# A change to a kernel

A Trainium2 kernel in raw Bass. Each change is traced through the code before it is run; then its result is given, and at the end why.

## The inputs

From the reference program:

~~~python
D_MODEL = 1024
BATCH = 1
SEQ = 256
DEPTH = 2
HEAD_DIM = 64
GROUP_WIDTH = D_MODEL // 2
GROUP_HEADS = GROUP_WIDTH // HEAD_DIM
RW_HEADS = GROUP_HEADS
RW_DIM = GROUP_WIDTH
DECAY_LORA = 64
AAA_LORA = 64
GATE_LORA = 128
RW_GN_EPS = 64e-5
MLA_HEADS = GROUP_HEADS
MLA_NOPE = HEAD_DIM
MLA_ROPE = HEAD_DIM // 2
MLA_V = HEAD_DIM
MLA_Q_RANK = D_MODEL // 4
MLA_KV_RANK = D_MODEL // 8
FOX_HEADS = GROUP_HEADS
FOX_DIM = GROUP_WIDTH
MOBA_HEADS = GROUP_HEADS
MOBA_DIM = GROUP_WIDTH
MOBA_BLOCK = 256
MOBA_TOPK = 3
MOBA_Q_CHUNK = 32
Q_BLOCK = 128
ROPE_THETA = 10000.0
NORM_EPS = 1e-6
D_FF = 256 * ((8 * D_MODEL // 3 + 255) // 256)
N_EXPERTS = 8
TOP_K = 2
D_EXPERT = 7 * D_MODEL // 2
RW_SIZES = (RW_DIM, RW_DIM, RW_DIM, DECAY_LORA, AAA_LORA, GATE_LORA)
RW_COLS = sum(RW_SIZES)
MLA_SIZES = (MLA_Q_RANK, MLA_KV_RANK, MLA_ROPE)
IN0_COLS = RW_COLS + sum(MLA_SIZES)
FOX_SIZES = (FOX_DIM, FOX_DIM, FOX_DIM, FOX_HEADS)
FOX_COLS = sum(FOX_SIZES)
D_MIX = D_MODEL
def setup_inputs(seed=0):
    out = dict(first_inputs(seed))
    for name, value in second_inputs(seed + 1).items():
        if name != "x":
            out[name + "_2"] = value
    return out
def setup_inputs(seed=0):
    import zlib
    import numpy as np
    out = dict(_drawn_inputs(seed))
    spreads = {}
    factors = {'rw_lnx_b_0': 2.743,
     'mla_qnorm_0': 2.702,
     'norm_gain_2': 4.323,
     'conv_b_2': 3.519,
     'gate_a_b_2': 35.868,
     'gate_x_b_2': 26.529}
    for name, (base, spread) in spreads.items():
        noise = np.random.default_rng([zlib.crc32(name.encode()), seed]).standard_normal(out[name].shape)
        drawn = base * np.exp(spread * noise) if base else spread * noise
        out[name] = __import__('jax').numpy.asarray(drawn.astype(out[name].dtype))
    for name, factor in factors.items():
        out[name] = (out[name] * factor).astype(out[name].dtype)
    return out
~~~

## The kernel

This version passes the check below. Parts that the changes do not touch are left out, as marked.

~~~python
from contextlib import ExitStack
import numpy as np
import concourse.bass as bass
from concourse import mybir
F32 = mybir.dt.float32
F32R = mybir.dt.float32r
BF16 = mybir.dt.bfloat16
I32 = mybir.dt.int32
ALU = mybir.AluOpType
ACT = mybir.ActivationFunctionType
AX_X = mybir.AxisListType.X
P = 128
T = 256
# ... lines 14 to 19 left out
GC = GW // P
E = 8
RING = 5
# ... lines 23 to 25 left out
N_IN0, N_OUT, N_FFN, N_IN1 = 9, 4, 33, 12
# ... lines 27 to 31 left out
N_EARLY = N_IN0 + N_OUT + N_FFN + N_IN1 + N_OUT
N_MOE = E * MOE_SLOTS
N_IN2 = 14
N_LATE = 2 * (N_IN2 + N_OUT)
# ... lines 36 to 43 left out
def rope_table(n_rot, theta, period, first=0):
    half = n_rot // 2
    inv = np.float32(theta) ** (-np.arange(0, n_rot, 2, dtype=np.float32) / np.float32(n_rot))
    ang = np.arange(T, dtype=np.float32)[None, :] * inv[:, None].astype(np.float32)
    cos, sin = np.ones((P, T), np.float32), np.zeros((P, T), np.float32)
    for f in range(P):
        if 0 <= f % period - first < n_rot:
            row = (f % period - first) % half
            cos[f], sin[f] = np.cos(ang[row]), np.sin(ang[row])
    return cos, sin
def rope_partner(n_rot, period, first=0):
    perm, half = np.zeros((P, P), np.float32), n_rot // 2
    for o in range(P):
        r = o % period - first
        if 0 <= r < half:
            perm[o + half, o] = -1.0
        elif half <= r < n_rot:
            perm[o - half, o] = 1.0
    return perm
def shape_constants():
    i, j = np.arange(P)[:, None], np.arange(P)[None, :]
    c = {}
    c["ident"] = (i == j)
    c["ones"] = np.ones((P, P))
    c["same_head"] = (i // HD == j // HD)
    c["centre"] = (i == j) - (i // HD == j // HD) / HD
    c["heads"] = np.concatenate([np.arange(NH)[None, :] == 2 * n + i // HD for n in range(GC)], 1)
    c["of_head"] = (np.arange(GC * P)[None, :] // HD == i) * 1.0
    strict, incl = (i < j), (i <= j)
    c["mask4"] = np.concatenate([strict, incl, strict, incl], 1)
    c["level1"] = (i == j + 1) & (i % 2 == 1)
    for m in (1,) + LEVELS:
        c[f"levelT{m}"] = (i // (2 * m) == j // (2 * m)) & (i // m < j // m)
    t, s = np.arange(T)[:, None], np.arange(T)[None, :]
    causal = np.where(s <= t, 0.0, NEG)
    gap = t - s
    count = ((gap >= 0) & (gap <= 128)) * 1.0 + ((gap >= 0) & (gap % 4 == 0)) + ((gap >= 0) & (gap % 16 == 0))
    dil = np.where(count > 0, np.log(np.maximum(count, 1)), NEG)
    for name, m in (("causal", causal), ("dilated", dil)):
        c[name] = np.concatenate([m[:P, :P], m[P:, :]], 1)
    stick = np.concatenate([strict, np.ones((P, P)), strict], 1)
    c["stick01"] = stick
    c["stick_add"] = np.where(stick > 0, 0.0, NEG)
    c["neg_tail"] = -1.0 * (i >= j)
    c["neg_ones"] = -np.ones((P, P))
    c["slot_iota"] = np.broadcast_to(np.arange(P), (P, P))
    lower = (np.arange(E)[None, :] < np.arange(E)[:, None]) * 1.0
    c["lower"] = np.broadcast_to(lower.reshape(1, E * E), (P, E * E))
# ... lines 92 to 98 stand in the diff
    qnorm=2, kvnorm=1, wa2=GW, g2=GW, wuq=2 * NH * P, wukv=NH * P + GW,
    foxbf=1, wf=DC * NH, router=DC * E, convw=2 * 2 * 4, convb=4, gab=4, gxb=4, lam=4,
    gaw=2 * 2 * P, gxw=2 * 2 * P)
def program(nc, x_dram, const_dram, param_dram, w_dram, out_dram, const_at):
    ctx = ExitStack()
    with ctx:
        def sb(name, cols, dt=F32):
            return ctx.enter_context(nc.sbuf_tensor(name, [P, cols], dt))
        def sem(name):
            return ctx.enter_context(nc.semaphore(name))
        with nc.sbuf_tensor("weight_ring", [P, DEEP * SLOT], F32) as ring:
            pass
        with ExitStack() as over:
            over.enter_context(nc.sbuf_tensor("ring_start", [P, 3 * SLOT], F32))
            scratch_b = over.enter_context(nc.sbuf_tensor("rwkv_scratch", [P, 7168], F32))
        with ExitStack() as over:
            pair_low = [over.enter_context(nc.sbuf_tensor(f"moe_pair_low{i}", [P, 2 * SLOT], F32R)) for i in range(PAIRS)]
            down_low = [over.enter_context(nc.sbuf_tensor("moe_down_low0", [P, SLOT], F32R))]
        split_ring = [sb(f"split_ring{i}", SLOT, F32R) for i in range(DEEP)]
        whi = split_ring[RING:]
        with nc.sbuf_tensor("attention_qk", [P, 2 * NH * T], F32) as mla_qk:
            pass
        uhi_ = sb("operand_high", DC * T, F32R)
        ulo_ = sb("operand_low", DC * T, F32R)
        hT_ = sb("hT", DC * T)
        with nc.sbuf_tensor("moe_down_high0", [P, SLOT], F32R) as down_high0:
            pass
        with nc.sbuf_tensor("late_y_low", [P, DC * T], F32R) as ylo_:
            pass
        yc_ = sb("ycat", DC * T)
        with ExitStack() as over:
            yhi = over.enter_context(nc.sbuf_tensor("expert_out_high", [P, D], F32R))
            ylo = over.enter_context(nc.sbuf_tensor("expert_out_low", [P, D], F32R))
        with nc.sbuf_tensor("late_y_high", [P, DC * T], F32R) as yhi_:
            pass
        sq_ = sb("squares", DC * T)
        cst = sb("constants", const_dram.shape[1])
        par_at, at = {}, 0
# ... lines 137 to 150 left out
        ARENA = 15872
        with nc.sbuf_tensor("arena", [P, ARENA], F32) as arena:
# ... lines 153 to 161 left out
        down_raw = [ring[:, 6 * SLOT:7 * SLOT], arena[:, ARENA - SLOT:ARENA]]
# ... lines 163 to 186 left out
        class Arena:
            def __init__(self, start=0):
                self.at = start
            def take(self, n):
# ... lines 191 to 193 left out
                return arena[:, a:a + n]
        def chunks(ap, c):
            return ap.rearrange("p (c t) -> p c t", c=c)
        banks = [ctx.enter_context(nc.psum_tensor(f"bank{i}", [P, 512], F32)) for i in range(8)]
        x_landed = sem("residual_landed")
        loaded = sem("inputs_loaded")
        tables_loaded = sem("tables_loaded")
        stored = sem("output_stored")
        landed = [sem(f"weights_landed{i}") for i in range(RING)]
        gate_landed, up_landed = [[sem(f"moe_{k}_landed{i}") for i in range(PAIRS)] for k in ("gate", "up")]
        down_landed = [sem(f"moe_down_landed{i}") for i in range(3)]
        late_landed = {i: sem(f"late_weights_landed{i}") for i in (4, 5, 6, 2, 3)}
        high = [sem("weights_high_ready"), sem("late_weights_high_ready")]
        split = [sem("weights_split"), sem("late_weights_split")]
        moe_high_ready, moe_split = sem("moe_weights_high_ready"), sem("moe_weights_split")
        flag_ready = sem("expert_passes_known")
        names = ("std_ready", "h_ready", "y_ready",
# ... lines 211 to 215 left out
                 "mla_sq", "mla_std", "mla_q", "mla_kv", "rope_in", "rope_done",
# ... lines 217 to 224 left out
        S = {n: sem(n) for n in names}
        class Channel:
            def __init__(self, which, filled, freed):
                self.which, self.filled, self.freed, self.np, self.nc = which, filled, freed, 0, 0
            def claim(self, pe, ahead=0):
                n = self.np + ahead
                if n >= len(self.which):
                    pe.wait_ge(self.freed, n - len(self.which) + 1)
                return banks[self.which[n % len(self.which)]]
# ... lines 234 to 237 left out
            def take(self, eng):
                eng.wait_ge(self.filled, self.nc + 1)
                return banks[self.which[self.nc % len(self.which)]]
# ... lines 241 to 244 left out
        A = Channel((0, 1, 6, 7), sem("psum_for_scalar"), sem("scalar_read_psum"))
        V = Channel((2, 3, 4, 5), sem("psum_for_vector"), sem("vector_read_psum"))
# ... lines 247 to 249 left out
            def own(self, ins):
                self.n += 1
                ins.then_inc(self.chain, 1)
                self.eng.wait_ge(self.chain, self.n)
            def lone(self, ins):
                self.n += 1
                ins.then_inc(self.chain, 1)
            def settle(self):
                self.eng.wait_ge(self.chain, self.n)
            def say(self, ins, name):
                self.said[name] = self.said.get(name, 0) + 1
                ins.then_inc(S[name], 1)
            def wait_said(self, name):
                self.eng.wait_ge(S[name], self.said[name])
# ... lines 264 to 268 left out
        rw_rk = chunks(ar.take(2 * GC * T), 2 * GC)
        rw_dl = chunks(ar.take(2 * T), 2)
# ... lines 271 to 274 left out
        rw_v = chunks(ar.take(GC * T), GC)
        g_ = chunks(ar.take(GC * T), GC)
# ... lines 277 to 280 left out
        logd = chunks(ar.take(GC * T), GC)
        iclr = chunks(ar.take(GC * T), GC)
        cs = chunks(ar.take(GC * T), GC)
        csx = chunks(ar.take(GC * T), GC)
# ... lines 285 to 292 left out
        qh = chunks(mla_qk[:, 0:NH * T], NH)
        kh = chunks(mla_qk[:, NH * T:2 * NH * T], NH)
        qlat = chunks(yc_[:, 0:2 * T], 2)
        kvl, kpe = yc_[:, 2 * T:3 * T], yc_[:, 3 * T:4 * T]
        att_area = arena[:, ARENA - (NL + 4) * 384:ARENA]
# ... lines 298 to 300 left out
        before = Arena(ARENA - (NL + 4) * 384)
# ... lines 302 to 308 left out
        Bs = chunks(scratch_b[:, 4096:5120], GC)
        Ks = chunks(scratch_b[:, 5120:6144], GC)
        Btok = mla_qk[:, 0:GW]
        Ktok = mla_qk[:, GW:2 * GW]
        gn_sq = arena[:, DECAYS:DECAYS + 2 * GW]
# ... lines 314 to 316 left out
        k2 = chunks(sq_[:, 0:GC * T], GC)
        bon = chunks(sq_[:, GC * T:2 * GC * T], GC)
        E1, E2, E3 = cs, csx, logd
        kk = chunks(scratch_b[:, 0:GC * T], GC)
        AT0, AT1 = arena[:, DECAYS:DECAYS + NH * 512], arena[:, 0:NH * 512]
        AT = [x.rearrange("p (h q s) -> p h q s", h=NH, q=4) for x in (AT0, AT1)]
        Dm, DmT, Gm = [chunks(arena[:, LEVEL + i * NH * P:LEVEL + (i + 1) * NH * P], NH) for i in range(3)]
        CTm = [chunks(scratch_b[:, i * NH * P:(i + 1) * NH * P], NH) for i in range(2)]
# ... lines 325 to 331 left out
        fq = chunks(a1.take(GC * T), GC)
        fk = chunks(a1.take(GC * T), GC)
        fv = a1.take(TT * GW).rearrange("p (a n) -> p a n", a=TT)
        mq = chunks(a1.take(GC * T), GC)
        mk = chunks(a1.take(GC * T), GC)
        mv = a1.take(TT * GW).rearrange("p (a n) -> p a n", a=TT)
        inv2 = a1.take(T)
        fz, fe, fl, fd, fnd = [a1.take(T) for _ in range(5)]
        r1a, r1b = att_area[:, 0:2 * T], att_area[:, 2 * T:4 * T]
        am = Arena()
        ttok = am.take(TT * D).rearrange("p (a n) -> p a n", a=TT)
        lg = am.take(TT * E)
        big = am.take(TT * E * E)
        big2 = am.take(TT * E * E)
        rank, selm, ex, comb, posm = [am.take(TT * E) for _ in range(5)]
        cnt = am.take(E)
        table = am.take((2 * E + 1) * 4).rearrange("p (e k) -> p e k", e=2 * E + 1)
        cur = am.take(4)
        m0, den = am.take(TT), am.take(TT)
        mcnt = am.take(2)
        oh = am.take(TT * P).rearrange("p (a s) -> p a s", a=TT)
        gslot = am.take(2)
        sigb = [am.take(2 * T) for _ in range(2)]
        hf = [am.take(2 * T) for _ in range(2)]
        inv1 = am.take(T)
        xg = chunks(mla_qk[:, 0:DC * T], DC)
        assert am.at <= ARENA - 4 * SLOT - 4 * 512 - T
        ah = Arena()
        hq = chunks(ah.take(GC * T), GC)
        hk = chunks(ah.take(GC * T), GC)
        hv = ah.take(TT * GW).rearrange("p (a n) -> p a n", a=TT)
        gate = chunks(ah.take(DC * T), DC)
        cq, ck = [chunks(ah.take(2 * T), 2) for _ in range(2)]
        cv = ah.take(TT * T).rearrange("p (a n) -> p a n", a=TT)
        LRU = ah.at
        bx = chunks(ah.take(2 * T), 2)
        xc = chunks(ah.take(2 * T), 2)
        lr, li, lt = [chunks(ah.take(2 * T), 2) for _ in range(3)]
        la, lu, lq = lr, li, bx
        zl, zb = [ah.take(4 * 384).rearrange("p (h n) -> p h n", h=4) for _ in range(2)]
        zw = zb
        LOGITS = ah.at
        late_Lg = [ah.take(384) for _ in range(NH)]
# ... lines 375 to 381 stand in the diff
        late_gain, late_root = tiny[:, 168:176], tiny[:, 176:184]
        stick_col = tiny[:, 184:186]
        cos_late, sin_late = yc_[:, 0:T], yc_[:, T:2 * T]
        nmx = tiny[:, 80:96].rearrange("p (n k) -> p n k", k=2)
        zsum = tiny[:, 96:112].rearrange("p (n k) -> p n k", k=2)
        rz = tiny[:, 112:128].rearrange("p (n k) -> p n k", k=2)
        LATE_ORDER = (8, 10, 11, 0, 1, 2, 3, 12, 4, 5, 9, 13, 6, 7) + tuple(range(N_IN2, N_IN2 + N_OUT))
        consumed = {}
        done = {}
        def place(n, late=0):
            return (4, 5, 6, 2, 3)[n % RING] if late else (n + 1) % RING
        def raw_slot(i):
            return ring[:, i * SLOT:(i + 1) * SLOT]
        moe_order = [("gate", 0), ("up", 0), ("gate", 1), ("up", 1)]
        for q in range(QN):
            moe_order += [("down", q - 1)] * (q >= 1) + [("gate", q + 2), ("up", q + 2)] * (q + 2 < QN)
        moe_order.append(("down", QN - 1))
        moe_at = {x: n for n, x in enumerate(moe_order)}
        FIRST, BEFORE = 2, 4
        def early_row(n):
            if n < N_IN0:
                return IN0_ORDER[n]
            at = N_IN0 + N_OUT + N_FFN
            return at + IN1_ORDER[n - at] if at <= n < at + N_IN1 else n
        def both(x):
            return x.rearrange("p (j t) -> p j t", j=2)
        def twice(x):
            return x.rearrange("p (o t) -> p o t", o=1).broadcast_to([P, 2, T])
        def moe_row(kind, q):
            e, j = divmod(q, MOE_STEPS)
            at = {"gate": max(3 * j - 1, 0), "up": max(3 * j, 1), "down": min(3 * j + 4, MOE_SLOTS - 1)}[kind]
            return W_MOE + e * MOE_SLOTS + at
        def moe_place(kind, q):
            if kind == "down" and q == QN - 1:
                return ring[:, 2 * SLOT:3 * SLOT], pair_low[1][:, 0:SLOT], pair_high[0][:, 0:SLOT]
            if kind == "down":
                return down_raw[q % 2], down_low[q % 2][:, :], down_high[q % 2][:, :]
            a = SLOT * (kind == "up")
# ... lines 420 to 430 left out
        def _(pe):
# ... lines 432 to 443 left out
            operand = {"pieces": 0, "first": {}}
            def operand_split(order=range(DC), pieces=2):
                for i in range(pieces):
                    operand["first"][order[i * DC // pieces]] = operand["pieces"] + i + 1
                operand["pieces"] += pieces
            def operand_piece(c):
                if c in operand["first"]:
                    pe.wait_ge(S["act_lo"], operand["first"].pop(c))
# ... lines 452 to 489 left out
            def project_first(ch, order=range(DC), x=u_parts, late=0):
# ... lines 491 to 494 left out
                mm(bank[:, :], zero16[:, :], zero16[:, 0:1].broadcast_to([P, 512]), stop=False)
# ... lines 496 to 531 left out
            def rope(x, n, which):
                for c in range(0, n, 2):
                    bank = V.claim(pe)
                    V.fill(mm(bank[:, :], C(f"partner_{which}"), x[:, c:c + 2, :]))
# ... lines 536 to 586 left out
            def partners(j2, evacuated):
                pe.wait_ge(A.freed, evacuated)
# ... lines 589 to 614 left out
            pe.wait_ge(S["rope_done"], 1 + NH // 2)
# ... lines 616 to 733 left out
            def out_projection(k, late=0, order=range(DC), pieces=2, x=u_parts, slots=N_OUT):
# ... lines 735 to 741 left out
            def out_part(i, j, cs_, bank_ahead=None):
                n = first_out + i
                if bank_ahead is not None:
                    pe.wait_ge(split[0], n + 1)
                    bank = V.claim(pe, bank_ahead)[:, :]
                    mm(bank, zero16[:, :], zero16[:, 0:1].broadcast_to([P, 512]), stop=False)
# ... lines 748 to 770 left out
            for _ in range(N_OUT - 2):
                project(V, 0, x=y_parts)
            operand_split(pieces=4)
            def ffn_gu(k, step):
                for g in range(2):
# ... lines 776 to 779 left out
                    if step == 0 and g == 0:
                        pe.wait_ge(A.freed, A.np)
                        mm(bank[:, :], zero16[:, :], zero16[:, 0:1].broadcast_to([P, 512]), stop=False)
# ... lines 783 to 803 left out
            def ffn_down(n, step):
# ... lines 805 to 807 left out
                hh, hl = chunks(hhi[step % 2][:, :], 2), chunks(hlo[step % 2][:, :], 2)
# ... lines 809 to 815 left out
            def ffn_last_down(n, step):
# ... lines 817 to 819 left out
                hh, hl = chunks(hhi[step % 2][:, :], 2), chunks(hlo[step % 2][:, :], 2)
# ... lines 821 to 830 left out
            for b in range(4, 8):
                last = mm(banks[b][:, :], zero16[:, :], zero16[:, 0:1].broadcast_to([P, 512]), stop=False)
# ... lines 833 to 839 left out
            pe.wait_ge(S["h_piece"], 4 + max(0, V.which[V.np % 4] - 3))
# ... lines 841 to 855 left out
            rope(mq, GC, "full")
# ... lines 857 to 863 left out
            rope(mk, GC, "full")
# ... lines 865 to 871 left out
            def fox_scores(h, bank):
                b, c = HD * (h % 2), h // 2
                for lo, q0, nk in ((0, 0, P), (P, P, T)):
                    o = bank[:, lo:lo + nk]
                    mm(o, fq[b:b + HD, c, q0:q0 + P], fk[b:b + HD, c, 0:nk], stop=False)
                    last = mm(o, pick[0:NH, h:h + 1].broadcast_to([NH, P]), fnd[0:NH, 0:nk], start=False)
# ... lines 878 to 882 left out
            pe.wait_ge(S["rope_done"], 1 + NH // 2 + GC)
            attention(head_scores(mq, mk), mv, 2 * NH)
            operand["first"] = {0: operand["pieces"] + 1, 4: operand["pieces"] + 2, 6: operand["pieces"] + 3}
            operand["pieces"] += 3
            for _ in range(N_OUT):
                project(V, 0, x=y_parts)
            bank = A.claim(pe)
            mm(bank[:, :], zero16[:, :], zero16[:, 0:1].broadcast_to([P, 512]), stop=False)
# ... lines 891 to 923 left out
            with pe.Fori(0, passes) as ps:
# ... lines 925 to 943 left out
                def down(q):
                    e, j = divmod(q, MOE_STEPS)
# ... lines 946 to 992 left out
                for q in range(QN):
                    e, j = divmod(q, MOE_STEPS)
# ... lines 995 to 1013 left out
            for l in range(2):
                operand_split(pieces=4)
                n0 = (3 + l) * NH
                def evacuated(slots_ago=0):
                    pe.wait_ge(A.freed, A.np - slots_ago)
                def scores(h):
                    bank = V.claim(pe)
                    b, c = HD * (h % 2), h // 2
                    q, k = hq[b:b + HD, c, :], hk[b:b + HD, c, :]
# ... lines 1023 to 1025 left out
                    pe.wait_ge(S["prob_ready"], n0 + h + 1)
                    bank = A.claim(pe)
                    for lo in (0, P, 2 * P):
                        last = tr(bank[:, lo:lo + P], late_Lg[h][:, lo:lo + P])
                    return A.fill(last)
                def weighted(h, PT_filled):
                    bank = V.claim(pe)
                    pe.wait_ge(A.freed, PT_filled)
                    for g in (h, h + 1):
                        o = bank[HD * (g % 2):HD * (g % 2) + HD, :]
                        mm(o[:, 0:T], hv[:, 0, g * HD:(g + 1) * HD], late_PT[g][:, 0:T], stop=False)
                        last = mm(o[:, P:T], hv[:, 1, g * HD:(g + 1) * HD], late_PT[g][:, T:T + P], start=False)
                    V.fill(last)
                project_first(A, late=1)
                bank = A.claim(pe)
                A.fill(sums_of_sums(bank, squares_low, 9 + 6 * l))
                project(A, 1)
                project(A, 1)
                if l == 0:
                    bank = A.claim(pe)
                    A.fill(sums_of_sums(bank, sq_, 12))
                pe.wait_ge(S["late_inv"], l + 1)
                bank = A.claim(pe)
                for a in range(TT):
                    last = tr(bank[:, a * P:(a + 1) * P], inv3[:, a * P:(a + 1) * P])
                A.fill(last)
                pe.wait_ge(S["conv_done"], l + 1)
                for w in (Pm("gaw"), Pm("gxw")):
                    bank = A.claim(pe)
                    for c in range(2):
                        last = mm(bank[:, c * T:(c + 1) * T], w[:, (2 * l + c) * P:(2 * l + c + 1) * P], xc[:, c, :])
                    A.fill(last)
                project(A, 1)
                evacuated(1)
                for h in range(4):
                    b, c = HD * (h % 2), h // 2
                    q, k = cq[b:b + HD, c, :], ck[b:b + HD, c, :]
                    bank = V.claim(pe)
                    mm(bank[:, 0:T], k[:, 0:P], q)
# ... lines 1065 to 1076 stand in the diff
                    mm(bank[:, 0:T], C("neg_tail"), zl[:, h, 0:T], stop=False)
                    mm(bank[:, P:T], C("neg_ones"), zl[:, h, T:T + P], start=False)
                    V.fill(mm(bank[:, T:T + P], C("neg_tail"), zl[:, h, T:T + P]))
                project_tok(A, 1)
                pe.wait_ge(S["rope_done"], 1 + NH // 2 + GC * (2 + l))
                scores(0)
                scores(1)
                project_tok(A, 1)
                scores(2)
                scores(3)
                scores(4)
                project(V, 1)
                scores(5)
                scores(6)
                scores(7)
                turned(0)
                first = turned(1)
                project(V, 1)
                pe.wait_ge(S["stick_w"], l + 1)
                for c in range(2):
                    bank = V.claim(pe)
                    for h in (2 * c, 2 * c + 1):
                        o = bank[HD * (h % 2):HD * (h % 2) + HD, :]
                        mm(o[:, 0:T], cv[:, 0, h * HD:(h + 1) * HD], zw[:, h, 0:T], stop=False)
                        last = mm(o[:, P:T], cv[:, 1, h * HD:(h + 1) * HD], zw[:, h, T:T + P], start=False)
                    V.fill(last)
                turned(2)
                second = turned(3)
                turned(4)
                weighted(0, first)
                project(V, 1)
                third = turned(5)
                turned(6)
                fourth = turned(7)
                weighted(2, second)
                project(V, 1)
                weighted(4, third)
                weighted(6, fourth)
                out_projection(2 + l, 1, (4, 5, 6, 7, 0, 1, 2, 3), 4, y_parts)
# ... lines 1116 to 1118 left out
        def _(act):
            st = Step(act, sem("scalar_step"))
# ... lines 1121 to 1125 left out
            def hi(n, late=0):
# ... lines 1127 to 1130 left out
                if before >= 0 and (late or not N_IN0 <= n < N_IN0 + N_OUT):
# ... lines 1132 to 1308 left out
            w0 = N_IN0 + N_OUT
# ... lines 1310 to 1387 left out
            with act.Fori(0, passes) as ps:
# ... lines 1389 to 1420 left out
                for q in range(QN):
                    e, j = divmod(q, MOE_STEPS)
# ... lines 1423 to 1459 left out
            for l in range(2):
                wl = l * (N_IN2 + N_OUT)
# ... lines 1462 to 1503 left out
                taken(hq[:, 0:2, :])
# ... lines 1505 to 1510 left out
                taken(hq[:, 2:4, :])
                hi(wl + 8, 1)
                done["rope_q", l] = A.nc
# ... lines 1514 to 1519 left out
                taken(hk[:, 0:2, :])
                hi(wl + 9, 1)
                taken(hk[:, 2:4, :])
                done["rope_k", l] = A.nc
# ... lines 1524 to 1573 left out
        def _(dve):
            st = Step(dve, sem("vector_step"))
# ... lines 1576 to 1579 left out
            st.lone(dve.memset(tiny[:, 132:133], 1.0))
            st.lone(dve.memset(tiny[:, 133:134], 0.0))
            st.lone(dve.memset(zero16[:, :], 0.0))
            st.settle()
            st.say(dve.memset(tiny[:, 134:135], 0.0), "zero_ready")
            def lo(n, late=0):
                dve.wait_ge(high[late], n + 1)
                k = place(n, late)
                high_ = high_buffer(n, late)
                tt(split_ring[k][:, :], raw_slot(k), high_[:, :].bitcast(F32), ALU.subtract).then_inc(split[late], 1)
            def attention(n0, scale, mask, y0, between=None):
                m384 = C(mask)
                for i in range(NH + LAG + 2):
                    if i < NH:
                        bank = V.take(dve)
                        if i >= NL:
                            dve.wait_ge(A.filled, done["attention", n0] + i - NL + 1)
                        V.free(stt(Lg[i % NL], bank[:, 0:384], scale, m384, ALU.mult, ALU.add))
                        dve.wait_ge(V.freed, V.nc)
                        st.lone(dve.tensor_reduce(nmx[:, i, 0:1], Lg[i % NL][:, 0:P], AX_X, ALU.max, negate=True))
                        st.say(dve.tensor_reduce(nmx[:, i, 1:2], Lg[i % NL][:, P:384], AX_X, ALU.max, negate=True), "nmax_ready")
                    if 1 <= i <= NH:
                        dve.wait_ge(S["exp_done"], n0 + i)
                        st.say(dve.reciprocal(rz[:, i - 1, :], zsum[:, i - 1, :]), "rz_ready")
                    if between is not None:
                        between(i)
                    h = i - LAG
                    if h >= 2 and h % 2 == 0:
                        bank = V.take(dve)
                        V.free(cp(ycat[:, y0 + h // 2 - 1, :], bank[:, 0:T]))
            def rope(x, n, tables, ta, tb, first=0):
                cos2, sin2 = [t.rearrange("p (o t) -> p o t", o=1).broadcast_to([P, 2, T]) for t in tables]
                ta, tb = chunks(ta, 2), chunks(tb, 2)
                for c in range(first, n, 2):
                    bank = V.take(dve)
                    x2 = x[:, c:c + 2, :]
                    V.free(tt(ta, bank[:, :].rearrange("p (c t) -> p c t", c=2), sin2, ALU.mult))
                    st.own(tt(tb, x2, cos2, ALU.mult))
# ... lines 1618 to 1623 stand in the diff
                    ins = stt(ulo[:, c, :], hT[:, c, :], gain_of(k, c), uhi[:, c, :].bitcast(F32), ALU.mult, ALU.subtract)
                    if c % 2:
                        st.say(ins, "act_lo")
                    else:
                        st.lone(ins)
            def add_out(n):
                bank = V.take(dve)
                V.free(tt(hT[:, 2 * n:2 * n + 2, :], hT[:, 2 * n:2 * n + 2, :], bank[:, :], ALU.add))
                dve.wait_ge(V.freed, V.nc)
                st.say(dve.memset(tiny[:, 135:136], 0.0), "h_piece")
            def scaled(dst, inv):
                bank = V.take(dve)
                V.free(tt(dst, both(bank[:, :]), twice(inv), ALU.mult))
            def lo_if(n, late):
                if n < (N_LATE if late else N_EARLY):
                    lo(n, late)
            lam = Pm("lam")
            L = lambda i: lam_t[:, 4 * i:4 * i + 4]
            def late_decay_start():
                dve.wait_ge(tables_loaded, 32)
                st.own(ts(L(2), lam, -1.0, None, ALU.mult))
                st.say(tt(L(0), L(2), lam, ALU.max), "lam_in")
                st.own(ts(L(6), lam, 0.0, None, ALU.min))
                first, second = [Pm("gains")[:, k * DC:(k + 1) * DC] for k in (4, 5)]
                st.lone(tt(late_gain, first, second, ALU.mult))
                st.own(tt(late_root, first, first, ALU.mult))
                st.say(ts(late_root, late_root, EPS, None, ALU.add), "late_gain")
            def late_decay():
                dve.wait_ge(S["lam_e"], 1)
                st.own(ts(L(3), L(1), 2.0, None, ALU.add))
                st.own(dve.reciprocal(L(3), L(3)))
                st.own(tt(L(3), L(3), L(1), ALU.mult))
                st.own(tt(L(4), L(3), L(3), ALU.mult))
                st.own(ts(L(5), L(4), 1.0 / 17, 1.0 / 15, ALU.mult, ALU.add))
                for k in (13, 11, 9, 7, 5, 3, 1):
                    st.own(tt(L(5), L(5), L(4), ALU.mult))
                    st.own(ts(L(5), L(5), 1.0 / k, None, ALU.add))
                st.own(tt(L(5), L(5), L(3), ALU.mult))
# ... lines 1662 to 1712 left out
            st.own(tt(cs8, cs8, mid.rearrange("p (n o) -> p n o", o=1).broadcast_to([P, 8, P]), ALU.subtract))
# ... lines 1714 to 1740 left out
            st.say(tt(kpe, kpe_sin, kpe_cos, ALU.add), "rope_done")
# ... lines 1742 to 1746 left out
            bon = chunks(sq_[:, GC * T:2 * GC * T], GC)
# ... lines 1748 to 1771 left out
            st.wait_said("rope_done")
            kpe2 = kpe.rearrange("p (o t) -> p o t", o=1).broadcast_to([P, 2, T])
# ... lines 1774 to 1778 left out
            rope(qh, NH - 2, mla_tables, rt1, rt2)
            keys_in(0)
            rope(qh, NH, mla_tables, rt1, rt2, first=NH - 2)
# ... lines 1782 to 1806 left out
            idb = C("ident").rearrange("p (o s) -> p o s", o=1).broadcast_to([P, 4, P])
# ... lines 1808 to 1810 left out
            def first_level():
                l1 = C("level1").rearrange("p (o s) -> p o s", o=1).broadcast_to([P, 4, P])
# ... lines 1813 to 1820 left out
            def first_turned(a):
                l1T = C("levelT1").rearrange("p (o s) -> p o s", o=1).broadcast_to([P, 4, P])
# ... lines 1823 to 1827 left out
            def level_block(a, n):
                lT = C(f"levelT{LEVELS[n]}").rearrange("p (o s) -> p o s", o=1).broadcast_to([P, NH, P])
# ... lines 1830 to 1920 left out
            lo(N_IN0 + N_OUT + 2)
# ... lines 1922 to 1940 left out
            w0 = N_IN0 + N_OUT
# ... lines 1942 to 1976 left out
            rope(mq, GC, (C("cos_full"), C("sin_full")), r1a, r1b)
# ... lines 1978 to 1988 left out
            rope(mk, GC, (C("cos_full"), C("sin_full")), r1a, r1b)
# ... lines 1990 to 2024 left out
            for n in range(N_OUT):
# ... lines 2026 to 2035 left out
            m3 = lambda x: x.rearrange("p (a o) -> p a o", o=1).broadcast_to([P, TT, E])
# ... lines 2037 to 2039 left out
            for a in range(TT):
                la_ = lg[:, a * E:(a + 1) * E]
                lj = la_.rearrange("p (o j) -> p o j", o=1).broadcast_to([P, E, E])
                le = la_.rearrange("p (e o) -> p e o", o=1).broadcast_to([P, E, E])
# ... lines 2044 to 2076 left out
            with dve.Fori(0, passes) as ps:
# ... lines 2078 to 2119 left out
                for q in range(QN):
                    e, j = divmod(q, MOE_STEPS)
# ... lines 2122 to 2153 left out
            m01 = C("stick01").rearrange("p (o n) -> p o n", o=1).broadcast_to([P, 4, 384])
            madd = C("stick_add").rearrange("p (o n) -> p o n", o=1).broadcast_to([P, 4, 384])
            for l in range(2):
                wl = l * (N_IN2 + N_OUT)
# ... lines 2158 to 2174 left out
                    bank = V.take(dve)
                    V.free(tt(gate[:, c:c + 2, :], both(bank[:, :]), twice(inv3), ALU.mult))
                    dve.wait_ge(V.freed, V.nc)
                    st.say(dve.memset(tiny[:, 157:158], 0.0), "gate_in")
                dve.wait_ge(A.freed, done["norm", 5 + l])
                st.say(dve.reciprocal(inv3, inv3), "late_inv")
                st.wait_said("late_inv")
                st.own(tt(bx, bx, twice(inv3), ALU.mult))
                for c in range(2):
                    w = lambda j: col("convw", (2 * l + c) * 4 + j)
                    st.own(ts(xc[:, c, :], bx[:, c, :], w(3), col("convb", 2 * l + c), ALU.mult, ALU.add))
                    for j in range(3):
                        sh = 3 - j
                        st.own(stt(xc[:, c, sh:T], bx[:, c, 0:T - sh], w(j), xc[:, c, sh:T], ALU.mult, ALU.add))
                st.say(dve.memset(tiny[:, 161:162], 0.0), "conv_done")
                st.lone(tt(cos_late, C("cos_part"), inv3, ALU.mult))
                st.lone(tt(sin_late, C("sin_part"), inv3, ALU.mult))
                lo(wl + 3, 1)
                lo(wl + 4, 1)
                if l == 0:
                    dve.wait_ge(A.freed, done["norm", 4])
                    st.own(dve.reciprocal(inv4, inv4))
                    for c in range(DC):
                        st.lone(stt(hT[:, c, :], hT[:, c, :], col("gains", 4 * DC + c), inv4, ALU.mult, ALU.mult))
                    st.settle()
                lo(wl + 5, 1)
                dve.wait_ge(A.freed, done["late_col", l])
                st.lone(ts(stick_col, inv_col, HD ** -0.5, None, ALU.mult))
                st.settle()
                for h in range(4):
                    bank = V.take(dve)
                    st.lone(stt(zb[:, h, 0:T], bank[:, 0:T], stick_col[:, 0:1], inv3, ALU.mult, ALU.mult))
                    V.free(stt(zb[:, h, T:T + P], bank[:, T:T + P], stick_col[:, 1:2], inv3[:, P:T], ALU.mult, ALU.mult))
                st.settle()
                dve.wait_ge(V.freed, V.nc)
                st.say(dve.memset(tiny[:, 158:159], 0.0), "stick_z")
                lo(wl + 6, 1)
                lo(wl + 7, 1)
                dve.wait_ge(S["stick_l"], l + 1)
# ... lines 2214 to 2220 stand in the diff
                st.own(dve.reciprocal(lq, lq))
                st.say(stt(lq, lt, -2.0, lq, ALU.mult, ALU.mult), "lru_q")
# ... lines 2223 to 2229 stand in the diff
                dve.wait_ge(V.freed, V.nc)
                st.say(dve.memset(tiny[:, 159:160], 0.0), "stick_arg")
                lo(wl + 9, 1)
                dve.wait_ge(S["lru_s"], l + 1)
                st.own(tt(lu, lu, lq, ALU.mult))
                for c in range(2):
                    st.lone(dve.tensor_tensor_scan(ycat[:, GC + c, :], la[:, c, :], lu[:, c, :], 0.0, ALU.mult, ALU.add))
                lo(wl + 10, 1)
                logits(0)
                logits(1)
                lo(wl + 11, 1)
                norms(0)
                norms(1)
                logits(2)
                logits(3)
                logits(4)
                lo(wl + 12, 1)
                norms(2)
                norms(3)
                norms(4)
                gate_in(4)
                logits(5)
                logits(6)
                logits(7)
                lo(wl + 13, 1)
                norms(5)
                norms(6)
                norms(7)
                gate_in(6)
                for c in range(2):
                    bank = V.take(dve)
                    V.free(cp(ycat[:, GC + 2 + c, :], bank[:, 0:T]))
                bank = V.take(dve)
                V.free(cp(ycat[:, 0, :], bank[:, 0:T]))
                lo(wl + 14, 1)
                dve.wait_ge(V.freed, V.nc)
                st.settle()
                dve.wait_ge(S["gate_done"], 3 * l + 1)
                gated(4)
# ... lines 2269 to 2288 left out
                for n in range(N_OUT):
# ... lines 2290 to 2304 left out
        def _(pool):
            st = Step(pool, sem("pool_step"))
# ... lines 2307 to 2329 left out
        def _(sp):
            sp.dma_start(hT_[:, :], x_dram).then_inc(x_landed, 16)
            c_head = const_at["same_head"][0]
            p_head = par_at["wa2"][0]
            sp.dma_start(cst[:, 0:c_head], const_dram[:, 0:c_head]).then_inc(loaded, 16)
            sp.dma_start(par[:, 0:p_head], param_dram[:, 0:p_head]).then_inc(loaded, 16)
            for n in range(N_EARLY):
                if n == 3:
                    sp.dma_start(cst[:, c_head:], const_dram[:, c_head:]).then_inc(tables_loaded, 16)
                    sp.dma_start(par[:, p_head:], param_dram[:, p_head:]).then_inc(tables_loaded, 16)
                if n >= RING:
                    sp.wait_ge(*consumed[0, n - RING])
                if n == N_IN0 + 3:
                    sp.wait_ge(A.freed, done["y", 1])
                sp.dma_start(raw_slot(place(n)), w_dram[early_row(n)]).then_inc(landed[place(n)], 16)
            sp.wait_ge(*consumed[0, N_EARLY - 1])
            def moe_load(kind, q):
                sp.dma_start(moe_place(kind, q)[0], w_dram[moe_row(kind, q)]).then_inc(moe_landing(kind, q)[0], 16)
            for x in moe_order[:FIRST]:
                moe_load(*x)
            sp.wait_ge(flag_ready, 1)
            passes = sp.value_load(passes_i[0:1, 0:1], min_val=1, max_val=2)
            downs = sp.snap(passes * QN + QN)
            surplus = {n: sp.snap(passes * (16 * n) + 16) for n in sorted({moe_landing(*x)[2] for x in moe_order[:2]})}
            with sp.Fori(0, passes) as ps:
                steps0, before0 = sp.snap(ps * QN), sp.snap(ps * QN + QN)
                for kind, q in moe_order[FIRST:]:
                    if kind == "down" and q == QN - 1:
                        sp.wait_ge(S["moe_gu"], steps0 + (QN + QN - 2))
                    elif kind == "down":
                        sp.wait_ge(S["moe_down"], steps0 + (QN + q - 1))
                    elif (kind, q) == ("gate", 1):
                        sp.wait_ge(S["moe_down"], before0)
                    elif kind == "gate":
                        sp.wait_ge(S["moe_gu"], steps0 + (QN + q - 2))
                    moe_load(kind, q)
                sp.wait_ge(S["moe_gu"], steps0 + 2 * QN)
                for x in moe_order[:FIRST]:
                    moe_load(*x)
            for x in moe_order[:FIRST]:
                landing, _, each = moe_landing(*x)
                sp.wait_ge(landing, surplus[each])
# ... lines 2372 to 2378 stand in the diff
                    sp.wait_ge(*consumed[1, n - RING])
                sp.dma_start(raw_slot(place(n, 1)), w_dram[late_row(n)]).then_inc(late_landed[place(n, 1)], 16)
            for n in range(4):
                cols = slice(2 * n * T, (2 * n + 2) * T)
                sp.wait_ge(S["out_ready"], n + 1)
                sp.dma_start(out_dram[:, cols], uT_[:, cols]).then_inc(stored, 16)
            sp.wait_ge(stored, 64)
def kernel(**inputs):
    import concourse.bacc as bacc
    from concourse.bass_utils import run_bass_kernel_spmd
    w = {k: np.asarray(v) for k, v in inputs.items()}
    def feature_major(v):
        return v.reshape(-1, P).T
    def slots(m):
        return m.reshape(DC, P, -1, SLOT_COLS).transpose(2, 1, 0, 3).reshape(-1, P, SLOT)
    def down_slots(m):
        return m.reshape(-1, 2, P, D).transpose(0, 2, 1, 3).reshape(-1, P, SLOT)
    def swiglu_slots(g, u, d):
        g, u, d = slots(g), slots(u), down_slots(d)
        order = [g[0], u[0]]
        for i in range(1, len(g)):
            order += [g[i], u[i], d[i - 1]]
        return np.stack(order + [d[-1]])
    w_in0 = w["w_in_0"]
    w_in0 = np.concatenate([w_in0[:, :1792 + 256 + 128], np.pad(w_in0[:, 1792 + 384:], ((0, 0), (HD, 32)))], 1)
    w_in1 = w["w_in_1"]
    stream = [slots(w_in0), slots(w["w_out_0"]),
              swiglu_slots(w["ffn_wg_0"], w["ffn_wu_0"], w["ffn_wd_0"]),
              slots(w_in1[:, :3 * GW]), slots(w_in1[:, 3 * GW + NH:]), slots(w["w_out_1"])]
    stream += [swiglu_slots(w["moe_wg_1"][e], w["moe_wu_1"][e], w["moe_wd_1"][e]) for e in range(E)]
    for l in range(2):
        stream += [slots(w["w_in_2"][l]), slots(w["w_out_2"][l])]
    stream = np.concatenate(stream)
    def uq():
        m = np.pad(w["mla_wuq_0"].reshape(256, NH, 96), ((0, 0), (0, 0), (0, 32)))
        return m.reshape(2, P, NH * P).transpose(1, 0, 2).reshape(P, -1)
    def ukv():
        m = w["mla_wukv_0"].reshape(P, NH, 128)
# ... lines 2417 to 2460 left out
~~~

## The check

Each version is built for the chip and then run in the instruction-level simulator with its race detector on. The run must end, and the outputs must be finite and agree with the reference within bounds. A version can fail by a data race, a semaphore race, a deadlock, NaN or inf, wrong values, a read of memory that it has not written, or a refusal by the build. The simulator fills memory that was never written with NaN and refuses most reads of bytes that still belong to an earlier tile. The race detector takes semaphore waits and drains, with what follows from them, as order. Queue order serves between TensorE's matmuls and transposes, except in the row-tile case below; on another engine it does not order a compute instruction's write after an earlier compute instruction's read, whatever the distance. It also counts as data races, when nothing orders them, two engines on one PSUM bank and 32-partition quadrant, reads included; two matmuls from different row tiles of one tiling mode into one bank and quadrant; and two Pool instructions in which different Q7 cores both read or both write the same 16 partitions, the cores being counted from each operand's start partition. A wait on an engine's compute instruction covers its earlier compute instructions. Most reads of SBUF or PSUM bytes last written under another tensor's name are refused, padding included.

## Change 1, to the kernel above

~~~diff
--- before.py
+++ after.py
@@ -92,7 +92,11 @@
     c["pick8"] = 8.0 * (np.arange(P)[:, None] == np.arange(NH)[None, :])
     for name, rot, theta, period, first in (("mla", 32, 1e4, 128, 64), ("full", 64, 1e4, 64, 0), ("part", 16, 5e5, 64, 0)):
         c[f"cos_{name}"], c[f"sin_{name}"] = rope_table(rot, theta, period, first)
-        c[f"partner_{name}"] = rope_partner(rot, period, first)
+        if name == "part":
+            f = np.arange(P)[:, None] % period
+            c["sin_part"] = np.where(f < rot // 2, -c["sin_part"], c["sin_part"])
+        else:
+            c[f"partner_{name}"] = rope_partner(rot, period, first)
     return {k: np.asarray(v, np.float32) for k, v in c.items()}
 PARAMS = dict(
     gains=8 * DC, mu=14, w0=GC, a0=GC, kkp=GC, kap=GC, rkp=GC, lnxg=GC, lnxb=GC,
@@ -375,7 +379,10 @@
         inv3, inv4 = ah.take(T), ah.take(T)
         late_PT = [arena[:, LRU + i * 384:LRU + (i + 1) * 384] for i in range(NH)]
         assert LRU + NH * 384 <= LRU + 10 * T + 4 * 384
-        hra, hrb = arena[:, LOGITS:LOGITS + 2 * T], arena[:, LOGITS + 2 * T:LOGITS + 4 * T]
+        swapped = [arena[:, LOGITS + i * GC * T:LOGITS + (i + 1) * GC * T] for i in range(2)]
+        turned_by = chunks(arena[:, LOGITS + 2 * GC * T:LOGITS + 3 * GC * T], GC)
+        SWAPS = [(0, 8, 8), (8, 0, 8), (16, 16, 48), (64, 72, 8), (72, 64, 8), (80, 80, 48)]
+        swap_landed = [sem("queries_swapped"), sem("keys_swapped")]
         assert a1.at <= ARENA - (NL + 4) * 384
         lam_t = tiny[:, 16:44]
         lam_s = tiny[:, 164:168]
@@ -1065,12 +1072,8 @@
                     V.fill(mm(bank[:, T:T + P], k[:, P:T], q[:, P:T]))
                 project(A, 1)
                 project(A, 1)
-                evacuated(1)
-                rope(hq, GC, "part")
                 project(A, 1)
                 project_tok(A, 1)
-                evacuated(1)
-                rope(hk, GC, "part")
                 pe.wait_ge(S["stick_n"], l + 1)
                 for h in range(4):
                     bank = V.claim(pe)
@@ -1618,6 +1621,15 @@
                     dve.wait_ge(V.freed, V.nc)
                     st.say(tt(x2, ta, tb, ALU.add), "rope_done")
                     st.wait_said("rope_done")
+            def rope_late(x, n, which):
+                other = chunks(swapped[which], GC)
+                cos4, sin4 = [t.rearrange("p (o t) -> p o t", o=1).broadcast_to([P, GC, T]) for t in (cos_late, sin_late)]
+                st.lone(tt(turned_by, x, cos4, ALU.mult))
+                dve.wait_ge(swap_landed[which], 16 * len(SWAPS) * n)
+                st.own(tt(other, other, sin4, ALU.mult))
+                for c in range(0, GC, 2):
+                    st.say(tt(x[:, c:c + 2, :], other[:, c:c + 2, :], turned_by[:, c:c + 2, :], ALU.add), "rope_done")
+                st.wait_said("rope_done")
             def x_lo(k, n):
                 dve.wait_ge(S["act_hi"], st.said.get("act_lo", 0) + 1)
                 for c in (2 * n, 2 * n + 1):
@@ -2214,7 +2226,7 @@
                 st.own(stt(zl, zb, 0.0, zl, ALU.max, ALU.add))
                 st.say(tt(zl, zl, m01, ALU.mult), "stick_n")
                 dve.wait_ge(A.freed, done["rope_q", l])
-                rope(hq, GC, (cos_late, sin_late), hra, hrb)
+                rope_late(hq, l + 1, 0)
                 lo(wl + 8, 1)
                 dve.wait_ge(S["lru_a"], l + 1)
                 st.own(ts(lq, lt, -1.0, 1.0, ALU.mult, ALU.add))
@@ -2223,7 +2235,7 @@
                 st.own(tt(zb, zb, madd, ALU.add))
                 st.own(tt(lu, li, xc, ALU.mult))
                 dve.wait_ge(A.freed, done["rope_k", l])
-                rope(hk, GC, (cos_late, sin_late), hra, hrb)
+                rope_late(hk, l + 1, 1)
                 for h in range(4):
                     bank = V.take(dve)
                     V.free(tt(zw[:, h, :], zb[:, h, :], bank[:, 0:384], ALU.add))
@@ -2372,7 +2384,16 @@
             def late_row(n):
                 l, i = divmod(n, N_IN2 + N_OUT)
                 return W_LATE + l * (N_IN2 + N_OUT) + LATE_ORDER[i]
+            def swap(x, which, evacuated):
+                sp.wait_ge(A.freed, evacuated)
+                for to, from_, n in SWAPS:
+                    sp.dma_start(swapped[which][to:to + n, :], x[from_:from_ + n, :]).then_inc(swap_landed[which], 16)
             for n in range(N_LATE):
+                l, i = divmod(n, N_IN2 + N_OUT)
+                if i == RING + 5:
+                    swap(hq.rearrange("p c t -> p (c t)"), 0, done["rope_q", l])
+                if i == RING + 6:
+                    swap(hk.rearrange("p c t -> p (c t)"), 1, done["rope_k", l])
                 if n == 2:
                     sp.wait_ge(S["moe_down"], downs)
                 if n >= RING:
~~~

### Trace

1. Hunks, in order.
- `shape_constants`: `partner_part` is dropped, and `sin_part` is negated on rows with `f < rot // 2`.
- Layout: `hra, hrb` give way to `swapped[0..1]`, `turned_by`, `SWAPS` and two semaphores `swap_landed`.
- PE: two `evacuated(1)` waits and two `rope(.., "part")` blocks go, which were V-bank claims.
- DVE: `rope_late` is added and replaces `rope` for `hq` and `hk`.
- SP: `swap` is added, called at `i == RING + 5` and `i == RING + 6`.

2. Is the arithmetic the same? `rope_partner(16, 64, 0)` has half 8. It sets `perm[o + half, o] = -1` for r in 0..7 and `perm[o - half, o] = 1` for r in 8..15. So row 0 gets -x[8] and row 8 gets +x[0]. The new table carries the sign on r in 0..7. `SWAPS` sends 8..15 to 0..7, 0..7 to 8..15, 72..79 to 64..71 and 64..71 to 72..79. Rows 16..63 and 80..127 are copied straight, where sine is 0. The counts 8+8+48+8+8+48 make 128, so every row of `swapped` is written and no NaN meets a zero. `sin_late` is `sin_part` times `inv3`, as before. The result is algebraically equal.

3. Does any printed line still ask for `partner_part`? The PE `rope` builds `partner_{which}`; its remaining printed late callers are removed and the early ones use "full". `c_head` is the offset of `same_head`, ahead of these tables.

4. Layout, in floats. `hq`, `hk`, `hv` take 3072, `gate` 2048, and `cq`, `ck`, `cv` 1536, so `LRU` = 6656. Five buffers of 512 give 9216, and `zl`, `zb` 3072 give `LOGITS` = 12288. `late_Lg` is 8 x 384 = 3072, to 15360; `inv3, inv4` end at 15872 = `ARENA`. `swapped[0]` is 12288..13312, `swapped[1]` 13312..14336, `turned_by` 14336..15360. They fill exactly the `late_Lg` range and stop at `inv3`; `late_PT` ends at 9728. No space is added.

5. Can the l=0 swap overwrite MoE data? `down_raw[1]` is 13824..15872, with SLOT = 2048. SP has already waited `S["moe_down"], downs` at n == 2. The swap also waits `A.freed` to `done["rope_q", 0]`; those A banks are filled by PE after its MoE matmuls, which wait on the split operands made by ACT and DVE. The old readers are therefore behind the wait.

6. Can the l=1 swap or `turned_by` write catch l=0 readers of `late_Lg`? The last readers are the PE transposes in `turned(7)`, which end in `A.fill`. ACT frees those banks in order before freeing the l=1 `hq` banks. Both SP (`sp.wait_ge(A.freed, evacuated)`) and DVE (`dve.wait_ge(A.freed, done["rope_q", l])`) wait beyond that. DVE and ACT writes to `late_Lg` precede `prob_ready`, which `turned` waits for.

7. `hq` itself. ACT's `taken(hq[:, 2:4, :])` precedes `done["rope_q", l] = A.nc`, the count DVE already used before reading `hq`. DVE's read into `turned_by` overlaps the DMA's read, which is harmless. The write into `x` comes after `swap_landed`, so the DMA reads are over, and after `st.own`, whose chain wait includes the earlier `lone`. `hk` follows the same path with `done["rope_k", l]`.

8. Same-engine order on DVE: the Trainium skill warns that the Vector engine's DRAIN does not make a read-after-write safe. `turned_by` and `other` are both covered by the chain wait in `own`. `rope_late(hk)` rewrites `turned_by` after `st.wait_said("rope_done")`, and `logits` writes `late_Lg` after the second such wait.

9. Semaphore sums. Six DMAs of 16 give 96; the wait is 96 for l=0 and 192 for l=1. The skill's DMA page warns that an intermediate count can be met by early engine completions, also across DMAs sharing a semaphore. Here the wait asks for the full sum of all six. The l=1 DMAs are issued only after A counts that follow DVE's l=0 wait, so they cannot fill it. `rope_done` gets two increments per call (c = 0, 2), GC = 4 per layer, matching PE's `1 + NH // 2 + GC * (2 + l)`.

10. Does SP block itself? Before n = 10 it has issued weights 0..9. Weight 9 waits on `consumed[1, 4]`; the definition is left out, but as raw data raw slot 4 is last read by `lo(wl + 4)`, ahead of the rope on DVE, and PE's projection index 4 then reads it split. Reaching `rope_q` needs projection index 4. Weight 10 then concerns slot 5, split by `lo(wl + 5)`, also earlier. Reaching `rope_k` needs projection 6, hence `lo(wl + 6)`, and ACT's `hi(wl + 8)`, `hi(wl + 9)`, whose weights are already issued. Could `hi(wl + 9)` need `lo(wl + 8)`? That comes after `rope_late(hq)`, which needs only swap q, already issued. Weight 10 is first taken after `hi(wl + 9)`, and `lo(wl + 10)` follows both ropes. At l=1, n = 28 and 29, the same holds. `done` is filled by the ACT block, written above SP's.

11. Removed PE waits. The two `evacuated(1)` guarded the partner matmuls' reads of `hq` and `hk`. `scores` still waits `rope_done`, and DVE waited for evacuation. The read of `cv` comes after the `turned(1)` claim: with four A banks, that claim, four after `cv`'s, requires `cv`'s bank freed. The `cq`/`ck` guard stays.

12. V channel: PE drops four claims per layer, DVE four takes. Four is the channel length, so bank numbering is unchanged. `dve.wait_ge(V.freed, V.nc)` inside `rope` goes too; the `zb` writes before it keep their own such wait ahead of `stick_z`, and the later `madd` update of `zb` uses `own`.

13. Legality: the swap is plain F32 to F32, SBUF to SBUF on SP, with partitions in dim 0 and contiguous 1024-element rows inside one tensor. DVE operands all start at partition 0, with stride-0 broadcasts of inputs only. Two semaphores are new; the full total is not printed.

14. Forecast: no fault found. The riskiest access is the swap DMA into the `late_Lg` range at l=1, which `sp.wait_ge(A.freed, evacuated)` closes. What remains is ACT's left-out `hi` waits. The version should pass.

Verdict before the run: it passes the check (chance of passing: 86 in 100).

### Result

The version passed the check. It also gave the right result on a Trainium2 chip.

## Why change 1 passed

A near version failed with a semaphore race:

~~~text
SemaphoreRace: SP (I-20949) increments semaphore 245:swapped_landed from 96 to 112 and is not ordered after DVE (I-19363)'s wait for it >= 96, which can be met by SP (I-20940) (incremented it to 16), SP (I-20941) (incremented it to 32), SP (I-20942) (incremented it to 48), SP (I-20943) (incremented it to 64), SP (I-20944) (incremented it to 80), SP (I-20945) (incremented it to 96) and also by SP (I-20941) (incremented it to 32), SP (I-20942) (incremented it to 48), SP (I-20943) (incremented it to 64), SP (I-20944) (incremented it to 80), SP (I-20945) (incremented it to 96) and this update: on hardware the wait may pass after either.
~~~

From that version to this one:

~~~diff
--- before.py
+++ after.py
@@ -383,5 +383,5 @@
         turned_by = chunks(arena[:, LOGITS + 2 * GC * T:LOGITS + 3 * GC * T], GC)
         SWAPS = [(0, 8, 8), (8, 0, 8), (16, 16, 48), (64, 72, 8), (72, 64, 8), (80, 80, 48)]
-        swap_landed = sem("swapped_landed")
+        swap_landed = [sem("queries_swapped"), sem("keys_swapped")]
         assert a1.at <= ARENA - (NL + 4) * 384
         lam_t = tiny[:, 16:44]
@@ -1626,5 +1626,5 @@
                 cos4, sin4 = [t.rearrange("p (o t) -> p o t", o=1).broadcast_to([P, GC, T]) for t in (cos_late, sin_late)]
                 st.lone(tt(turned_by, x, cos4, ALU.mult))
-                dve.wait_ge(swap_landed, 16 * len(SWAPS) * n)
+                dve.wait_ge(swap_landed[which], 16 * len(SWAPS) * n)
                 st.own(tt(other, other, sin4, ALU.mult))
                 for c in range(0, GC, 2):
@@ -2227,5 +2227,5 @@
                 st.say(tt(zl, zl, m01, ALU.mult), "stick_n")
                 dve.wait_ge(A.freed, done["rope_q", l])
-                rope_late(hq, 2 * l + 1, 0)
+                rope_late(hq, l + 1, 0)
                 lo(wl + 8, 1)
                 dve.wait_ge(S["lru_a"], l + 1)
@@ -2236,5 +2236,5 @@
                 st.own(tt(lu, li, xc, ALU.mult))
                 dve.wait_ge(A.freed, done["rope_k", l])
-                rope_late(hk, 2 * l + 2, 1)
+                rope_late(hk, l + 1, 1)
                 for h in range(4):
                     bank = V.take(dve)
@@ -2388,5 +2388,5 @@
                 sp.wait_ge(A.freed, evacuated)
                 for to, from_, n in SWAPS:
-                    sp.dma_start(swapped[which][to:to + n, :], x[from_:from_ + n, :]).then_inc(swap_landed, 16)
+                    sp.dma_start(swapped[which][to:to + n, :], x[from_:from_ + n, :]).then_inc(swap_landed[which], 16)
             for n in range(N_LATE):
                 l, i = divmod(n, N_IN2 + N_OUT)
~~~

The change broke most easily at the landing count of the six-DMA swap. In the near version both swaps incremented one `swap_landed`, and SP issues the key swap without waiting for DVE's query wait: only `sp.wait_ge(A.freed, evacuated)` and weight waits stand before it. The message shows the effect. DVE's wait for 96 can be met by I-20940 to I-20945, or by I-20941 to I-20945 plus I-20949, likely a key-swap DMA, with I-20940 still missing. DVE could then multiply unlanded rows.

The rule is the Trainium skill's: engine completions of a later DMA can fill an earlier one's count, so where a wait asks only for one buffer's count while another is in flight, each in-flight buffer needs its own semaphore.

In this version `swap_landed[which]` holds only one tensor's swaps, so 6 × 16 = 96 needs all six DMAs, and 192 needs all twelve. The layer-1 increments come after the layer-0 wait: `rope_late` says `rope_done` after that wait, PE's `scores` waits for `rope_done`, and the layer-1 fills whose evacuation SP awaits come later on PE. In the shared version that order did not exist between the query wait and the key swap of one layer.

The trace in hindsight. The forecast was right. Step 9 decided it: it asked whether another DMA could fill the count, and found the full sum of six per semaphore and the layer-1 order; it did not dwell on the query and key split that the near version lacked.

Step 10 has wrong slots. It says "raw slot 4 is last read by `lo(wl + 4)`", but `place(4, 1)` is 3. It says "Weight 10 then concerns slot 5", but `place(10, 1)` is 4. Its waits on weights 4 and 5 are right, so the conclusion stands.

Steps 6 and 10 lean on left-out lines: ACT's writes and frees, its `hi` waits, and `consumed`. The pass settles these doubts, and the semaphore total in step 13, for the build and the simulator; the separate chip run gave the right result.

To carry over. When a change adds several groups of DMAs, check that no later group can be issued on the same semaphore before the wait for the earlier group's full count has passed, unless it is ordered after all of that group's increments; otherwise give each group in flight its own semaphore.
